# A change to a kernel

A Trainium2 kernel in Tile. Each change is traced through the code before it is run; then its result is given, and at the end why.

## The inputs

From the reference program:

~~~python
D_MODEL = 1024
BATCH = 1
SEQ = 1024
DEPTH = 1
CTX_LEN = 256
GRID_W = 64
SSD_HEADS = 16
SSD_HEAD_DIM = 64
D_SSD = SSD_HEADS * SSD_HEAD_DIM
SSD_GROUPS = 2
SSD_HEADS_PER_GROUP = SSD_HEADS // SSD_GROUPS
D_STATE = 128
CONV_W = 5
CHUNK = 128
D_XBC = D_SSD + 2 * SSD_GROUPS * D_STATE
ATTN_Q_HEADS = 16
ATTN_KV_HEADS = 4
HEAD_DIM = 64
GQA_GROUP = ATTN_Q_HEADS // ATTN_KV_HEADS
D_ATTN = ATTN_Q_HEADS * HEAD_DIM
ROPE_THETA = 10000.0
Q_BLOCK = 128
D_MIX = D_SSD + D_ATTN
OFF_Z = 0
OFF_Q = OFF_Z + D_SSD
OFF_XBC = OFF_Q + D_ATTN
OFF_DT = OFF_XBC + D_XBC
OFF_K = OFF_DT + 2 * SSD_HEADS
OFF_V = OFF_K + ATTN_KV_HEADS * HEAD_DIM
D_IN_PROJ = OFF_V + ATTN_KV_HEADS * HEAD_DIM
MOE_GROUPS = 4
EXPERTS_PER_GROUP = 4
N_EXPERTS = MOE_GROUPS * EXPERTS_PER_GROUP
TOP_K_IN_GROUP = 2
D_EXPERT = 256
F32 = jnp.float32
D_MIX_2 = D_MODEL
D_POOL = D_MIX_2 // 2
D_SSM = D_MIX_2 - D_POOL
POOL_WINDOWS = (2, 4, 8, 16)
N_POOL_GROUPS = len(POOL_WINDOWS)
SSM_GROUP = 16
def setup_inputs(seed=0):
    out = dict(first_inputs(seed))
    for name, value in second_inputs(seed + 1).items():
        if name != "x":
            out[name + "_2"] = value
    return out
def setup_inputs(seed=0):
    import zlib
    import numpy as np
    out = dict(_drawn_inputs(seed))
    spreads = {}
    factors = {'ctx': 8.0,
     'c_ctx': 6.806,
     'b_mod': 4.61,
     'conv_b': 8.0,
     'd_skip': 200.0,
     'ssd_norm_g': 8.0,
     'q_norm_g': 8.0,
     'k_norm_g': 8.0,
     'ln1_b': 9.574,
     'b_rg': 49.357,
     'b_re': 64.0,
     'ln2_b': 20.367,
     'norm_mix_2': 6.107,
     'pool_scale_2': 6.838,
     'lam_re_2': 64.0,
     'lam_im_2': 41.408,
     'log_dt_2': 42.48,
     'b_re_2': 58.16,
     'b_im_2': 58.6,
     'c_re_2': 57.392,
     'c_im_2': 57.776,
     'b_glu_2': 200.0,
     'norm_ffn_2': 16.274,
     'norm_final_2': 22.495}
    for name, (base, spread) in spreads.items():
        noise = np.random.default_rng([zlib.crc32(name.encode()), seed]).standard_normal(out[name].shape)
        drawn = base * np.exp(spread * noise) if base else spread * noise
        out[name] = __import__('jax').numpy.asarray(drawn.astype(out[name].dtype))
    for name, factor in factors.items():
        out[name] = (out[name] * factor).astype(out[name].dtype)
    return out
~~~

## The kernel

This version passes the check below. Parts that the changes do not touch are left out, as marked.

~~~python
import math
from contextlib import ExitStack
import numpy as np
import concourse.bass as bass
import concourse.tile as tile
from concourse import mybir
BF = mybir.dt.bfloat16
F = mybir.dt.float32
R = mybir.dt.float32r
I32 = mybir.dt.int32
U32 = mybir.dt.uint32
AF = mybir.ActivationFunctionType
# ... lines 13 to 21 left out
NB = L // 128
# ... lines 23 to 98 left out
class Kernel:
# ... lines 100 to 107 left out
    def rsqrt(self, pool, out, v, tag, shape, split=False):
        nc = self.nc
        s = pool.tile(shape, F, name=tag + "s")
        nc.scalar.activation(s, v, AF.Sqrt)
        def rest():
            r = pool.tile(shape, F, name=tag + "r")
            nc.vector.reciprocal(r, s)
            t = pool.tile(shape, F, name=tag + "t")
            nc.vector.tensor_mul(t, r, r)
            nc.vector.tensor_mul(t, t, v)
            nc.vector.tensor_scalar(t, t, -0.5, 1.5, op0=OP.mult, op1=OP.add)
            nc.vector.tensor_mul(out, r, t)
        return rest if split else rest()
# ... lines 121 to 187 left out
    def conditioned(self, sm, s5_steps, zp, whp, wlp, wsp, toks):
        nc, tc, A = self.nc, self.tc, self.A
        V, P = nc.vector, nc.gpsimd
# ... lines 191 to 197 left out
        with es:
# ... lines 199 to 207 left out
            for k in range(8):
# ... lines 209 to 228 left out
                for v, sl, E in ((0, slice(S, mid), V), (0, slice(mid, T), P), (1, slice(0, S), P)):
                    sh, sc = mod[:, k, 0, v:v + 1], mod[:, k, 1, v:v + 1]
                    nc.scalar.activation(hH[:, k, sl], xt[:, sl], AF.Identity, bias=sh, scale=sc)
                    E.tensor_scalar(xt[:, sl], xt[:, sl], sc, sh, op0=OP.mult, op1=OP.add)
# ... lines 233 to 242 left out
    def proj_tok(self, sm):
# ... lines 244 to 252 left out
        with es:
# ... lines 254 to 339 left out
            def heads(ps, n, tab, tb):
# ... lines 341 to 360 left out
                rr = tp.tile([128, 8], F, name="nr")
                self.rsqrt(tp, rr[:, :n], v[:, :n], "n", [128, n])
                V.tensor_mul(o3, o3, rr[:, :n].unsqueeze(2).to_broadcast([128, n, 64]))
# ... lines 364 to 585 left out
        st = room[32:64, 256:2304]
# ... lines 587 to 589 left out
    def ssd(self):
        nc, tc, A = self.nc, self.tc, self.A
        V, P = nc.vector, nc.gpsimd
# ... lines 593 to 595 left out
        with es:
# ... lines 597 to 681 left out
            def gains(n):
                i, hq = divmod(n, 4)
                V.tensor_mul(E[n], E[n], cbm[:, i, hq // 2, :].unsqueeze(1).to_broadcast([128, 4, 128]))
# ... lines 685 to 715 left out
            with tc.manual_schedule(engines={ET.PE, ET.DVE, ET.Pool}):
# ... lines 717 to 726 left out
                gains(0)
# ... lines 728 to 737 left out
                for n in range(N + 4):
# ... lines 739 to 774 left out
                    if n + 1 < N:
                        gains(n + 1)
# ... lines 777 to 801 left out
        st = sp.tile([128, n], F, name="wst")
# ... lines 803 to 809 left out
        st = self.wo_st[k] = self.wo_s.tile([128, D], F, name="wst")
# ... lines 811 to 813 left out
        g, st = self.off["ssd_norm_g"][0] + k, self.wo_st.pop(k)
        h, l = self.wo_w[k] = [hp.tile([128, D], R, name="wh") if hp else self.wo_y.tile([128, D], R, name=f"y{2 * k + i}") for i in range(2)]
        nc.scalar.activation(h, st, AF.Copy, scale=self.vcol[:, g:g + 1])
# ... lines 817 to 819 left out
    def ssd_normal(self, t, z):
# ... lines 821 to 827 left out
        ss, r = (self.wo_l.tile([128, 2], F, name=n) for n in ("ss", "rs"))
# ... lines 829 to 833 left out
        root = self.rsqrt(self.wo_l, r, ss, "wo", [128, 2], split=True)
# ... lines 835 to 851 left out
    def wout_ssd(self):
        nc, tc, A = self.nc, self.tc, self.A
        V, P = nc.vector, nc.gpsimd
# ... lines 855 to 909 left out
    def attention(self):
# ... lines 911 to 916 left out
        with es:
# ... lines 918 to 925 left out
            P, split, pvs, bank = {}, {}, {}, {}
# ... lines 927 to 986 left out
            def transposes(n):
# ... lines 988 to 994 left out
                split[n] = pt, wp.tile([128, 4, 128], R, name="ph", bufs=4), wp.tile([128, 4, 128], R, name="pl", bufs=4)
            def high(n):
                if n in split:
                    nc.scalar.copy(split[n][1], split[n][0])
            def low(n):
                if n in split:
                    V.tensor_sub(split[n][2], split[n][0], split[n][1])
            def values(n):
# ... lines 1003 to 1009 left out
                _, ph, pl = split[n]
# ... lines 1011 to 1013 left out
            def evacuate(n):
                g = n // NBT
                b, j = divmod(g, 4)
                pv = pvs[g]
                lo, hi = wp.tile([64, 512], F, name="lo", bufs=1), wp.tile([64, 512], F, name="hi", bufs=1)
                nc.scalar.copy(lo, pv[64:])
                nc.scalar.copy(hi, pv[:64])
                r = lambda t: t.rearrange("p (a e q) -> p a e q", a=2, e=2)
                for e in range(2):
                    nc.gpsimd.tensor_add(oT[b][64 * e:64 * e + 64, 2 * j:2 * j + 2, :], r(hi)[:, :, e, :], r(lo)[:, :, e, :])
            with tc.manual_schedule(engines={ET.PE, ET.Activation, ET.DVE, ET.Pool}):
                for s in range(-AHEAD, NBT * NG):
# ... lines 1026 to 1036 left out
                    if last:
                        evacuate(s)
# ... lines 1039 to 1041 left out
    def wout_attn(self):
        nc, tc, A = self.nc, self.tc, self.A
        V, P = nc.vector, nc.gpsimd
# ... lines 1045 to 1048 left out
        with es:
# ... lines 1050 to 1087 left out
            split, us, norm = {}, {}, {}
            def columns(t):
                lh, ll = split[t] = wp.tile([128, 8, 128], R, name="lh"), wp.tile([128, 8, 128], R, name="ll")
# ... lines 1091 to 1093 left out
            def product(t, n):
                lh, ll = split[t]
# ... lines 1096 to 1102 left out
                    st[t] = wp.tile([128, 2, 6], F, name="st")
# ... lines 1104 to 1107 left out
            def sums(t, n):
                V.bn_stats(st[t][:, n, :], us[t][:, 512 * n:512 * n + 512])
            def scales(t):
                sc, nb = norm[t] = self.ln_scale(wp, st[t])
# ... lines 1112 to 1126 left out
            def normal(t):
                u, x1 = us[t], self.xs[:, t, :]
                sc, nb = norm[t]
                nc.scalar.activation(u, u, AF.Identity, bias=nb, scale=sc)
                hm = wp.tile([128, D], F, name="hm")
                E = P if t == NB - 1 else V
                E.tensor_mul(hm, u, gg)
                E.tensor_add(hm, hm, bb)
                nc.sync.dma_start(self.h_dram[128 * t:128 * t + 128, :], hm)
                if t == NB - 1:
                    nc.scalar.activation(x1, u, AF.Copy, scale=ALPHA)
                    P.tensor_mul(x1, x1, lg1)
                else:
                    V.scalar_tensor_tensor(x1, u, ALPHA, lg1, op0=OP.mult, op1=OP.mult)
                P.tensor_add(x1, x1, lb1)
                nc.sync.dma_start(self.u[128 * t:128 * t + 128, :], x1)
# ... lines 1143 to 1146 left out
            with tc.manual_schedule(engines={ET.PE, ET.Activation, ET.DVE, ET.Pool}):
                for t in range(NB):
                    if t:
# ... lines 1150 to 1153 left out
                        sums(t - 1, 1)
# ... lines 1155 to 1158 left out
                        normal(t - 1)
                    gated(t, 0)
                    sums(t, 0)
# ... lines 1162 to 1167 left out
                sums(t, 1)
                scales(t)
                logits(t)
                normal(t)
# ... lines 1172 to 1175 left out
    def ln_scale(self, wp, st):
        V = self.nc.vector
        mv = wp.tile([128, 2], F, name="mv")
        V.bn_aggr(mv, st)
        v = wp.tile([128, 1], F, name="lv")
        V.tensor_scalar(v, mv[:, 1:2], 1e-5, None, op0=OP.add)
        sc = wp.tile([128, 1], F, name="lsc")
        self.rsqrt(wp, sc, v, "ln", [128, 1])
        nb = wp.tile([128, 1], F, name="lnb")
        V.scalar_tensor_tensor(nb, mv[:, 0:1], -1.0, sc, op0=OP.mult, op1=OP.mult)
        return sc, nb
    def route(self):
        nc, tc, A = self.nc, self.tc, self.A
        V, P = nc.vector, nc.gpsimd
# ... lines 1190 to 1338 left out
    def moe(self):
        nc, tc, A = self.nc, self.tc, self.A
        V, P = nc.vector, nc.gpsimd
# ... lines 1342 to 1489 left out
    def s5_prepare(self, cp, s5_es, pps):
        nc, tc, A = self.nc, self.tc, self.A
        V, P = nc.vector, nc.gpsimd
# ... lines 1493 to 1614 left out
                    for q in range(2):
                        yield
                        pk = pps[0].tile([128, 4, 128], F, name="tp", bufs=2)[:16]
                        for j in range(4):
                            g = 8 * q2 + 4 * q + j
                            for i in range(2):
                                nc.tensor.matmul(pk[:, j, :], bb[rows, i, g, :], CA[rows, i, g, 0:8, :], start=(i == 0), stop=(i == 1))
                        nc.scalar.copy(K[:, 4 * q:4 * q + 4, :], pk)
                    gs = slice(16 * q2 + g2, 16 * q2 + 16, 2)
                    dg = cp.tile([16, 8, 16], F, name="s5g")
                    V.tensor_mul(dg, dd[:, gs].unsqueeze(2).to_broadcast([16, 8, 16]),
                                 self.ident[:16, :16].unsqueeze(1).to_broadcast([16, 8, 16]))
                    V.tensor_add(K[:, :, 0:16], K[:, :, 0:16], dg)
                    for j in range(8):
                        nc.scalar.dma_start(self.s5_k[16 * j:16 * j + 16, gs, 16 * j:], K[:, :, 0:128 - 16 * j])
    def rms_part(self, wp, x, junk, ss, last):
        nc = self.nc
        p = wp.tile([128, 1], F, name="rp", bufs=4)
        nc.scalar.activation(junk, x, AF.Square, accum_out=p)
        if not last:
            nc.vector.tensor_scalar(ss, p, 1.0 / D, 1e-6, op0=OP.mult, op1=OP.add)
            return
        v, r = wp.tile([128, 1], F, name="rv", bufs=2), wp.tile([128, 1], F, name="rr", bufs=2)
        nc.vector.tensor_scalar(v, p, 1.0 / D, ss, op0=OP.mult, op1=OP.add)
        self.rsqrt(wp, r, v, "rr", [128, 1])
        return r
    def mixer_load(self, i, j, st):
        st = st.rearrange("p (k c) -> p k c", k=4)
        self.nc.sync.dma_start(st, self.A["w_in_2"][i, 4 * j:4 * j + 4].rearrange("k p c -> p k c"))
        return st
    def mixer_split(self, j, st):
        nc = self.nc
        o = self.off["norm_mix"][0]
        out = []
        for k in range(4):
            gm = self.vcol[:, o + 4 * j + k:o + 4 * j + k + 1]
            h, l = self.w2p.tile([128, 512], R, name="wh"), self.w2p.tile([128, 512], R, name="wl")
            nc.scalar.activation(h, st[:, k, :], AF.Copy, scale=gm)
            nc.vector.scalar_tensor_tensor(l, st[:, k, :], gm, h, op0=OP.mult, op1=OP.subtract)
            out.append((h, l))
        return out
    def split_T(self, pp, x, hT, lT, t, bufs=None):
        nc = self.nc
        for i in range(2):
            pt = pp.tile([128, 4, 128], F, name="tp", **({"bufs": bufs} if bufs else {}))
            for j in range(4):
                k = 4 * i + j
                nc.tensor.transpose(pt[:, j, :], x[:, 128 * k:128 * k + 128], self.ident)
            s = (slice(None), slice(4 * i, 4 * i + 4), slice(128 * t, 128 * t + 128))
            nc.scalar.copy(hT[s], pt)
            nc.vector.tensor_sub(lT[s], pt, hT[s])
    def second(self):
        nc, tc, A = self.nc, self.tc, self.A
        if self.stages < 8:
            self.w2_es.close()
            return
        V, P = nc.vector, nc.gpsimd
        self.x2 = self.dram.tile([NB, 128, D], F, name="x2")
        h_es, y_es, z_es = ExitStack(), ExitStack(), ExitStack()
        yp = y_es.enter_context(tc.tile_pool(name="ycat", bufs=1, side="right", reuse_waits="tile"))
        self.yc = yp.tile([128, 8, L], F, name="yc")
        hp = h_es.enter_context(tc.tile_pool(name="h2", bufs=1, reuse_waits="tile"))
        hH, hL = (hp.tile([128, NB, 8, 128], R, name=f"h2{c}") for c in "HL")
        rb = hp.tile([128, L], F, name="rb")
        zp = z_es.enter_context(tc.tile_pool(name="ssm_z", bufs=1, side="right", reuse_waits="tile"))
        Z = zp.tile([128, 32, 128], F, name="Z")
        es = ExitStack()
        with es:
            pool = lambda name, bufs=1, **kw: es.enter_context(tc.tile_pool(name=name, bufs=bufs, reuse_waits="tile", **kw))
            wp, pp = pool("l2_w", 1), pool("l2_ps", 2, space=PS)
            u, x2 = (d.rearrange(r, t=8) for d, r in ((self.u[:], "(c t) d -> t c d"), (self.x2[:].rearrange("b p d -> (b p) d"), "(c t) d -> t c d")))
            rs = wp.tile([128, NB], F, name="rs")
            xs = [wp.tile([128, D], F, name=f"x{t}") for t in range(NB)]
            lg2, lb2 = (wp.tile([128, D], F, name=n) for n in ("lg2", "lb2"))
            for i, x in enumerate((lg2, lb2)):
                row = A["ln2"][i:i + 1]
                nc.scalar.dma_start(x, bass.AP(tensor=row.tensor, offset=row.offset, ap=[[0, 128]] + list(row.ap[1:])))
            for t in range(NB):
                nc.sync.dma_start(xs[t], u[t])
            one = lambda n, bufs=2: wp.tile([128, 1], F, name=n, bufs=bufs)
            nm, rq = {}, {}
            def sums(t):
                x = xs[t]
                st, mv, v, sc = wp.tile([128, 2, 6], F, name="st", bufs=2), wp.tile([128, 2], F, name="mv", bufs=3), one("v"), one("sc", 3)
                for n in range(2):
                    V.bn_stats(st[:, n, :], x[:, 512 * n:512 * n + 512])
                V.bn_aggr(mv, st)
                V.tensor_scalar(v, mv[:, 1:2], 1e-5, None, op0=OP.add)
                nm[t] = mv[:, 0:1], sc, self.rsqrt(wp, sc, v, f"ln{t % 2}", [128, 1], split=True)
            def normal(t, fast):
                x = xs[t]
                mean, sc, rest = nm[t]
                if fast:
                    V.scalar_tensor_tensor(x, x, mean, lg2, op0=OP.subtract, op1=OP.mult)
                    rest()
                    V.scalar_tensor_tensor(x, x, sc, lb2, op0=OP.mult, op1=OP.add)
                else:
                    rest()
                    nb = one("nb")
                    V.scalar_tensor_tensor(nb, mean, -1.0, sc, op0=OP.mult, op1=OP.mult)
                    nc.scalar.activation(x, x, AF.Identity, bias=nb, scale=sc)
            def gains(t):
                x = xs[t]
                V.tensor_mul(x, x, lg2)
                P.tensor_add(x, x, lb2)
            def columns(t):
                for i in range(2):
                    pt = pp.tile([128, 4, 128], F, name="tp")
                    for j in range(4):
                        k = 4 * i + j
                        nc.tensor.transpose(pt[:, j, :], xs[t][:, 128 * k:128 * k + 128], self.ident)
                    s = slice(4 * i, 4 * i + 4)
                    nc.scalar.copy(hH[:, t, s, :], pt)
                    V.tensor_sub(hL[:, t, s, :], pt, hH[:, t, s, :])
            def squares(t):
                sq, p, v = wp.tile([128, D], F, name="sq"), one("p"), one("rv")
                nc.scalar.activation(sq, xs[t], AF.Square, accum_out=p)
                V.tensor_scalar(v, p, 1.0 / D, 1e-6, op0=OP.mult, op1=OP.add)
                rq[t] = self.rsqrt(wp, rs[:, t:t + 1], v, "rr", [128, 1], split=True)
            mm = {}
            def product(t, ks):
                if ks[0] == 0:
                    mm[t] = pp.tile([128, 512], F, name="mm", bufs=4)
                for k in ks:
                    self.mm3(mm[t], hH[:, t, k, :], hL[:, t, k, :], *self.w2[k], k == 0, k == 7)
            def evacuate(t):
                nc.scalar.activation(Z[:, :, 16 * t:16 * t + 16], mm[t].rearrange("p (g h) -> p g h", h=16), AF.Copy, scale=rs[:, t:t + 1])
            with tc.manual_schedule(engines={ET.PE, ET.DVE, ET.Activation, ET.Pool}):
                sums(0)
                normal(0, True)
# ... lines 1745 to 1766 stand in the diff
                pr = pp.tile([128, 512], F, name="tp")
                for j in range(4):
                    t = 4 * i + j
                    dg = wp.tile([128, 128], F, name="dg", bufs=2)
                    P.tensor_scalar(dg, self.ident, rs[:, t:t + 1], 0.0, op0=OP.mult, op1=OP.add)
                    nc.tensor.matmul(pr[:, 128 * j:128 * j + 128], self.ones, dg, start=True, stop=True)
                nc.scalar.copy(rb[:, 512 * i:512 * i + 512], pr)
            self.dump("x2", self.x2[:])
        if self.stages < 9:
            z_es.close()
            h_es.close()
            self.w2_es.close()
            y_es.close()
            return
        self.mixers(hH, hL, rb, Z, h_es, z_es)
        self.out2(y_es)
    def mixers(self, hH, hL, rb, Z, h_es, z_es):
        nc, tc, A = self.nc, self.tc, self.A
        V, P = nc.vector, nc.gpsimd
        vc, off = self.vcol, self.off
        es = ExitStack()
        s_es = ExitStack()
        sp = s_es.enter_context(tc.tile_pool(name="ssm_s", bufs=1, side="right", reuse_waits="tile"))
        U = Z
        LT = [self.yc[:, 4 + q, :].rearrange("p (g n) -> p g n", g=8) for q in range(4)]
        for q in range(4):
            nc.sync.dma_start(LT[q], self.s5_k[:, 8 * q:8 * q + 8, :])
        E = sp.tile([128, 2, 16, 129], F, name="E")
        pa = sp.tile([128, 2, 17, 16], F, name="pa")
        nai = sp.tile([128, 2, 16], F, name="nai")
        V.memset(E[:, :, :, 0:1], 0.0)
        nc.sync.dma_start(pa, self.s5_a[:])
        for i, j in enumerate((1, 16)):
            V.tensor_scalar(nai[:, i, :], pa[:, 1, j, :], -1.0, None, op0=OP.mult)
        man = ExitStack()
        with es, man:
            pool = lambda name, bufs=1, **kw: es.enter_context(tc.tile_pool(name=name, bufs=bufs, reuse_waits="tile", **kw))
            pp = pool("mx_ps", 1, space=PS)
            cp = pool("pl_c", 1, side="right")
            with tc.tile_pool(name="w2s", bufs=1, reuse_waits="tile") as ip:
                w2 = [w for j in range(2) for w in self.mixer_split(j, self.mixer_load(0, j, ip.tile([128, 2048], F, name="wst")))]
                rc = self.row(cp, "rc", A["pool_rc"], 64)
                wpl = ip.tile([128, 4, 128], F, name="wpl")
                nc.sync.dma_start(wpl, A["w_pool"])
                wph, wpll = cp.tile([128, 4, 128], R, name="wph"), cp.tile([128, 4, 128], R, name="wpll")
                nc.scalar.copy(wph, wpl)
                self.psub(wpll, wpl, wph)
                IT = [ip.tile([128, 16, 128], F, name=f"IT{i}") for i in range(2)]
                for i in range(2):
                    nc.sync.dma_start(IT[i], self.s5_in[i])
                man.enter_context(tc.manual_schedule(engines={ET.PE, ET.DVE, ET.Pool}))
                for q in range(8):
                    pt = pp.tile([128, 4, 128], F, name="tp", bufs=4)
                    for j in range(4):
                        g = 4 * q + j
                        nc.tensor.transpose(pt[:, j, :], Z[:, g, :], self.ident)
                    nc.scalar.copy(U[:, 4 * q:4 * q + 4, :], pt)
                for q in range(4):
                    for i in range(2):
                        pt = pp.tile([128, 4, 128], F, name="tp", bufs=4)
                        for j in range(4):
                            gp = 4 * q + j
                            for g2 in range(2):
                                r = slice(64 * g2, 64 * g2 + 64)
                                nc.tensor.matmul(pt[r, j, :], IT[i][:, gp, r], U[:, 2 * gp + g2, :], start=True, stop=True, tile_position=(0, 64 * g2))
                        (nc.scalar.copy if i else V.tensor_copy)(E[:, i, 4 * q:4 * q + 4, 1:129], pt)
            pw = pool("pl_w", 1, side="right")
            CA = []
            def load_ca(q, pool):
                CA.append(pool.tile([128, 2, 4, 128], F, name=f"CA{q}"))
                nc.sync.dma_start(CA[q], self.s5_out[:, :, 4 * q:4 * q + 4, :].rearrange("i p g n -> p i g n"))
            load_ca(0, pw)
            us = [self.yc[:, g, :] for g in range(4)]
            psums = {}
            def project(g, n):
                ps = psums[n] = pp.tile([128, 512], F, name="mm", bufs=4)
                o, t = slice(128 * g, 128 * g + 128), slice(4 * n, 4 * n + 4)
                for k in range(8):
                    self.mm3(ps, w2[k][0][:, o], w2[k][1][:, o], hH[:, t, k, :], hL[:, t, k, :], k == 0, k == 7)
            def scaled(g, n):
# ... lines 1847 to 2119 left out
~~~

## The check

Each version is built for the chip and then run in the instruction-level simulator with its race detector on. The run must end, and the outputs must be finite and agree with the reference within bounds. A version can fail by a data race, a semaphore race, a deadlock, NaN or inf, wrong values, a read of memory that it has not written, or a refusal by the build. The simulator fills memory that was never written with NaN and refuses most reads of bytes that still belong to an earlier tile. Tile gives a tile its slot at its first write; tiles of one tag take their slots in the order in which the code first writes them, while other ready work may be reordered; a deadlock over slots is found when the kernel is built.

## Change 1, to the kernel above

~~~diff
--- before.py
+++ after.py
@@ -1745,22 +1745,29 @@
                 sums(1)
                 columns(0)
                 normal(1, True)
+                squares(0)
                 sums(2)
+                sums(3)
                 for t in range(NB):
                     product(t, range(4))
-                    squares(t)
+                    if t:
+                        evacuate(t - 1)
+                    if t + 3 < NB:
+                        normal(t + 3, False)
+                    if t + 4 < NB:
+                        sums(t + 4)
                     if t + 1 < NB:
                         columns(t + 1)
+                        squares(t + 1)
                     if t == 0:
+                        rq[0]()
                         normal(2, True)
-                    rq[t]()
-                    if 2 < t + 2 < NB:
-                        gains(t + 2)
                     if t + 3 < NB:
-                        sums(t + 3)
-                        normal(t + 3, False)
+                        gains(t + 3)
+                    if t + 1 < NB:
+                        rq[t + 1]()
                     product(t, range(4, 8))
-                    evacuate(t)
+                evacuate(NB - 1)
                 for t in range(NB):
                     nc.sync.dma_start(x2[t], xs[t])
             for i in range(2):
~~~

### Trace

1. The diff, hunk by hunk, all inside `manual_schedule(engines={ET.PE, ET.DVE, ET.Activation, ET.Pool})`:
 - `squares(0)` moves ahead of the loop: tags `sq`, `p`, `rv`, `rrs`.
 - `sums(3)` is added after `sums(2)`: tags `st`, `mv`, `v`, `sc`, `ln1s`.
 - In the loop, `squares(t)` is removed and `squares(t + 1)` is placed after `columns(t + 1)`.
 - `evacuate(t)` becomes `evacuate(t - 1)`, placed after the first half product of `t`, plus a final `evacuate(NB - 1)`: PSUM tag `mm`, tiles `Z`, `rs`.
 - `normal(t + 3, False)` now precedes `sums(t + 4)`, and both precede `columns(t + 1)`: tags `nb`, `ln*r`, `ln*t`, `ln*s`, `v`, `mv`.
 - At t = 0, `rq[0]()` is called before `normal(2, True)`, after all of the above.
 - `gains(t + 2)` becomes `gains(t + 3)`; `rq[t]()` becomes `rq[t + 1]()`.

2. Buffer counts. `wp` is `pool("l2_w", 1)`, so a tag without its own count has one slot. `st` has 2, `mv` 3, `v` 2, `sc` 3, `nb` 2, `p` 2 and `rv` 2. `rsqrt` creates `s = pool.tile(shape, F, name=tag + "s")` with no `bufs`, so `ln0s`, `ln1s` and `rrs` have one slot each. With NB = L // 128 and `rearrange(r, t=8)`, NB is 8.

3. The new order, by hand. Prologue: sums 0, normal 0, sums 1, columns 0, normal 1, squares 0, sums 2, sums 3. Trip 0: half product 0, normal 3, sums 4, columns 1, squares 1, `rq[0]`, normal 2, gains 3, `rq[1]`, second half. Trip 1: half product 1, evacuate 0, normal 4, sums 5, columns 2, squares 2, gains 4, `rq[2]`, second half. Trip 4: evacuate 3, normal 7, no sums, columns 5, squares 5, gains 7, `rq[5]`. Trip 7: half product, evacuate 6, second half, then evacuate 7.

4. Does each x have its values before columns reads them? columns 2 runs in trip 1 after normal 2 in trip 0; columns 3 in trip 2 after normal 3 and gains 3 in trip 0; columns 7 in trip 6 after gains 7 in trip 4. Rows 0 to 2 take the fast path, which already applies `lg2` and `lb2`, and gains starts at 3. Every row is treated once. This closes.

5. Does evacuate read a written `rs` column? `rq[0]()` comes in trip 0 and evacuate 0 in trip 1; `rq[7]()` comes in trip 6 and evacuate 7 after trip 7. At most two `mm` accumulators are live, against four slots. This closes.

6. Does `rrs`, one slot, jam in trip 0? squares 0 writes it, and squares 1 issues another `nc.scalar.activation(s, v, AF.Sqrt)` before `rq[0]()` has read the first. That ACT Sqrt waits for `nc.vector.reciprocal(r, s)` in `rq[0]()`. On DVE, the work ahead of that reciprocal from columns 1 on is the subtractions of columns 1 and the `tensor_scalar` of squares 1. These need ACT copies and the ACT Square, all issued before the waiting Sqrt. So `rrs` taken alone only stalls ACT until DVE arrives. `rv` holds rows 0 and 1 in its two slots, which is enough.

7. Does `ln{t % 2}` jam in the prologue? sums 2 writes `ln0s` after normal 0 ran `rest()` of row 0. sums 3 writes `ln1s` after normal 1 ran `rest()` of row 1. Both earlier owners have been read. This closes.

8. Does it jam in trip 0? After the prologue, `ln0s` holds s(2) and `ln1s` holds s(3). normal 3 calls `rest()` of row 3, which reads s(3) and frees `ln1s`. Then sums 4 calls `self.rsqrt(wp, sc, v, f"ln{t % 2}", ...)` with 4 % 2 = 0, so its Sqrt first writes `ln0s`. That one slot still belongs to s(2). The reader of s(2) is the reciprocal in `rest()` of row 2, reached only through `normal(2, True)`, which trip 0 issues after sums 4, columns 1, squares 1 and `rq[0]()`.

9. Can the wait be met the way the one in step 6 is?
 - ACT: Sqrt of sums 4 waits for the DVE reciprocal of row 2. Behind it in ACT order come `nc.scalar.copy(hH[:, 1, s, :], pt)` twice and the Square of row 1.
 - DVE: ahead of the row 2 reciprocal stand `V.tensor_sub(hL[:, 1, s, :], pt, hH[:, 1, s, :])` and the `tensor_scalar` of squares 1 that reads `p`.
 - The subtraction reads the `hH` that the ACT copy writes, and that copy is behind the blocked Sqrt.
 The circle is: ACT Sqrt(4), DVE reciprocal(2), DVE subtraction of columns 1, ACT copy of columns 1, ACT Sqrt(4). The Trainium skill's overview of PSUM states that the ScalarE and VectorE queues are strict FIFO, so neither can step past its head.

10. Could reordering at build break the circle? Both ACT and DVE are listed in this block's `manual_schedule`, so the order of the code is taken as the order on each of them. Row 2 and row 4 share a tag with first writes in code order, so s(4) cannot go ahead of s(2) either, and a second slot does not exist.

11. `v` in the same place: rows 2 and 3 fill its two slots, and normal 3 releases the one of row 3 before sums 4. If the freed slot is taken, `v` passes; if the slots rotate, v(4) lands on that of row 2, whose last reader `tensor_mul(t, t, v)` is later on DVE itself. The circle in step 9 needs neither answer.

12. Later trips: sums 5 (`ln1s`) follows normal 3, and sums 6 (`ln0s`) follows normal 4 of trip 1. Each is preceded by the rest of its predecessor. Only row 2 is out of step, because its `normal` comes after sums 4.

13. The remaining places: `mv` and `sc`, three slots each, hold rows 2 to 4 in trip 0. `st` is released by each `bn_aggr`. The operands and engines of every moved instruction are unchanged. No other fault appears.

14. Weighing: the slot circle on `ln0s` in trip 0 does not depend on timing, and comes before any output exists. Waits over tile slots are examined when the kernel is built, so the forecast is a deadlock reported there.

Verdict before the run: it deadlocks (chance of passing: 4 in 100).

### Result

The version deadlocked.

~~~text
DeadlockException: Deadlock detected!
Tile ln0s_18090 (needed by I-18091, InstActivation from kernel.py::111) is waiting for a slot of tag 'ln0s' (without tag= or offset=, a tile's tag is its name) of pool 'l2_w' (bufs=1); all of that tag's slots are held by ln0s_18047.
If the tiles on a line above must be live at the same time, raise bufs= for their tag or give some of them another tag.
  line 2123, in kernel: with tile.TileContext(nc) as tc:
~~~

## Trying a fix

Steps 8 and 9 found this: `ln0s_18090`, first written by I-18091, is row 4's root; `ln0s_18047` is row 2's, held with bufs=1. The added early `sums(t + 4)` set it off. `normal(2, True)` must precede it; moving `rq[0]()` too ends step 6's overlap on `rrs`.

~~~diff
--- before.py
+++ after.py
@@ -1755,4 +1755,7 @@
                     if t + 3 < NB:
                         normal(t + 3, False)
+                    if t == 0:
+                        rq[0]()
+                        normal(2, True)
                     if t + 4 < NB:
                         sums(t + 4)
@@ -1760,7 +1763,4 @@
                         columns(t + 1)
                         squares(t + 1)
-                    if t == 0:
-                        rq[0]()
-                        normal(2, True)
                     if t + 3 < NB:
                         gains(t + 3)
~~~

Row 2's reciprocal now stands on DVE before the sums of row 4, and its own Sqrt and inputs come from the prologue, so `ln0s` is freed without any ACT work behind Sqrt(4). `rrs` and both `v` slots are free likewise. No tile or byte is added, and each row keeps its arithmetic. Later trips already release each root before its successor. The remaining risk is a second fault hidden by the first, which the trace did not show. Chance of passing: 92 in 100.

The patched version passed the check.

The run confirms that the order with both lines moved builds and passes; it was not run on a chip. It cures the fault. Row 2's values and `rq[0]()` now precede columns 1 on DVE. Moving `normal(2, True)` without `rq[0]()` was not tried. In the cause, "must precede it" is too strong: roots of rows 2 and 4 in separate slots would also break the circle.

## Why change 1 failed

The deciding rule is that a new tile waits for its slot's holder to be released, and on in-order engines that release must not lie behind work that the waiting write holds up. The shared tag comes from `f"ln{t % 2}"`. In the earlier kernel `sums(3)` followed `normal(2, True)`, and each later row's `sums` was followed at once by its own `normal`, so row 2's root was read before row 4's was written.

On a chip. The build stops while the instructions are being ordered, so no program exists and nothing reaches a chip.

The trace in hindsight. The forecast of a deadlock was right. Steps 8 and 9 decided it.

Step 13 is false in "`mv` and `sc`, three slots each, hold rows 2 to 4 in trip 0": `sc` is first written in `rest()`, so trip 0 writes only sc(3) and sc(2); sc(4) comes with `normal(4, False)` in trip 1. It holds for `mv`.

Step 10 rested on a reading of `manual_schedule`, which is not printed; the reported deadlock fits it. Step 11 left the slot choice for `v` open, and the patched version does not settle it, because rows 2 and 3 are both read before `sums(4)` there. Step 6's finding that `rrs` alone only stalls was not run on its own, since the patched version also moves `rq[0]()`.

To carry over. When a change moves a tile's first write or its last use, list for each tag, with its slot count, which last use releases the slot that the next first write needs, and check whether that use sits on an in-order engine behind work that the waiting write holds up.
